# A change to a kernel

A Trainium2 kernel in raw Bass. Each change is traced through the code before it is run; then its result is given, and at the end why.

## The inputs

From the reference program:

~~~python
D_MODEL = 2048
BATCH = 1
SEQ = 256
DEPTH = 1
CHUNK = 64
D_MIX = D_MODEL
D_A = D_MIX // 2
D_B = D_MIX // 4
D_C = D_MIX - D_A - D_B
CONV_A = 3
GMLP_BLOCK = 128
HEADS_B = 4
HEAD_DIM_B = D_B // HEADS_B
CONV_C = 31
D_IN = 3 * D_A + 2 * D_B + 2 * D_C
N_EXPERTS = 32
N_GROUPS = 8
EXPERTS_PER_GROUP = N_EXPERTS // N_GROUPS
TOP_K = 2
D_EXPERT = D_MODEL // 4
MOE_BLOCK = 256
LN_EPS = 1e-5
DEEPNORM_ALPHA = (2 * DEPTH) ** 0.25
DEEPNORM_BETA = (8 * DEPTH) ** -0.25
kernel_name = "hybrid_conv_gmlp_conformer_grouped_moe_deepnorm"
_drawn_inputs = setup_inputs
def setup_inputs(seed: int = 0) -> dict:
    key = jax.random.key(seed)
    ks = jax.random.split(key, 24)
    L, D, E, F = DEPTH, D_MODEL, N_EXPERTS, D_EXPERT
    nrm = lambda k, shape, scale: jax.random.normal(k, shape, jnp.float32) * scale
    return {
        "x": nrm(ks[0], (BATCH, SEQ, D), 1.0),
        "ln_in_g": 1.0 + nrm(ks[1], (D,), 0.02),
        "ln_in_b": nrm(ks[2], (D,), 0.02),
        "w_in": nrm(ks[3], (L, D, D_IN), D ** -0.5),
        "conv_a": nrm(ks[4], (L, CONV_A, D_A), CONV_A ** -0.5),
        "gate_ws": nrm(ks[5], (L, HEADS_B, GMLP_BLOCK, GMLP_BLOCK), GMLP_BLOCK ** -0.5),
        "gate_bs": 1.0 + nrm(ks[6], (L, HEADS_B, GMLP_BLOCK), 0.1),
        "ln_v_g": 1.0 + nrm(ks[7], (L, D_B), 0.02),
        "ln_v_b": nrm(ks[8], (L, D_B), 0.02),
        "conv_c": nrm(ks[9], (L, CONV_C, D_C), CONV_C ** -0.5),
        "conv_c_b": nrm(ks[10], (L, D_C), 0.02),
        "ln_c_g": 1.0 + nrm(ks[11], (L, D_C), 0.02),
        "ln_c_b": nrm(ks[12], (L, D_C), 0.02),
        "w_out": nrm(ks[13], (L, D_MIX, D), DEEPNORM_BETA * D_MIX ** -0.5),
        "ln1_g": 1.0 + nrm(ks[14], (L, D), 0.02),
        "ln1_b": nrm(ks[15], (L, D), 0.02),
        "w_router": nrm(ks[16], (D, E), D ** -0.5),
        "b_router": nrm(ks[17], (E,), 0.01),
        "w1": nrm(ks[18], (L, E, D, F), D ** -0.5),
        "w3": nrm(ks[19], (L, E, D, F), D ** -0.5),
        "w2": nrm(ks[20], (L, E, F, D), DEEPNORM_BETA * F ** -0.5),
        "ln2_g": 1.0 + nrm(ks[21], (L, D), 0.02),
        "ln2_b": nrm(ks[22], (L, D), 0.02),
    }
def setup_inputs(seed=0):
    import zlib
    import numpy as np
    out = dict(_drawn_inputs(seed))
    spreads = {}
    factors = {'ln_v_g': 8.0,
     'ln_v_b': 14.447,
     'conv_c_b': 3.38,
     'ln_c_g': 13.762,
     'ln_c_b': 8.0,
     'ln2_g': 7.641,
     'ln2_b': 7.818}
    for name, (base, spread) in spreads.items():
        noise = np.random.default_rng([zlib.crc32(name.encode()), seed]).standard_normal(out[name].shape)
        drawn = base * np.exp(spread * noise) if base else spread * noise
        out[name] = __import__('jax').numpy.asarray(drawn.astype(out[name].dtype))
    for name, factor in factors.items():
        out[name] = (out[name] * factor).astype(out[name].dtype)
    return out
~~~

## The kernel

This version passes the check below. Parts that the changes do not touch are left out, as marked.

~~~python
from contextlib import ExitStack
import concourse.bass as bass
from concourse import mybir
P = 128
F32 = mybir.dt.float32
F32R = mybir.dt.float32r
I32 = mybir.dt.int32
ALU = mybir.AluOpType
ACT = mybir.ActivationFunctionType
AX_X = mybir.AxisListType.X
EPS = 1e-5
ALPHA = 2.0 ** 0.25
FAR = 1e30
def hybrid_layer(nc, x, ln_in_g, ln_in_b, w_in, conv_a, gate_ws, gate_bs, ln_v_g, ln_v_b,
                 conv_c, conv_c_b, ln_c_g, ln_c_b, w_out, ln1_g, ln1_b, w_router, b_router,
                 w1, w3, w2, ln2_g, ln2_b, out):
    _, SEQ, D = x.shape
    TT = SEQ // P
    KT = D // P
    TAPS_A, D_A = conv_a.shape[1:]
    TAPS_C, D_C = conv_c.shape[1:]
# ... lines 22 to 27 left out
    CW = 512
    CT = CW // P
    NG, GE = 8, 4
    CAP = 64
    BLOCKS = SEQ // CAP
# ... lines 33 to 40 left out
    HALF = KT // 2
    SPLIT_FILLS = 32
    COMBINED = (4, 2)
# ... lines 44 to 47 left out
    PAD_A, PAD_C = TAPS_A - 1, TAPS_C - 1
    assert TT == 2 and BLK == P and D_A == 2 * CW and D_B == D_C == CW and HEADS == CT
    assert TWO * STEP_UNITS % SLOTS == 0 and PAIRS % TWO == 0
    UNIT = 4
    UNITS = KT // UNIT
    U_LEN = UNIT * CW
    UNIT_FLOATS = 2 * U_LEN
    assert UNIT_FLOATS == HALF * CW == TT * D
    N_UNITS = N_MIX * UNITS
    SPLITS = 3
    PRODUCTS = ((0, 0), (0, 1), (1, 0))
    GROUPS = KT // 4
# ... lines 60 to 66 left out
    assert len(in_cols) == N_IN
    with ExitStack() as ctx:
        def sb(name, shape, dt=F32):
            return ctx.enter_context(nc.sbuf_tensor(name, shape, dt))
        def sem(name):
            return ctx.enter_context(nc.semaphore(name))
        def aligned():
            return (nc.sbuf_base + 31) // 32 * 32
        ring_at = aligned()
# ... lines 76 to 79 left out
        c_at = aligned()
        area_c = sb("area_c", [P, KT, SEQ])
        d_at = aligned()
        area_d = sb("area_d", [P, KT, SEQ])
        area_g = sb("area_g", [P, 2, D])
        psum = ctx.enter_context(nc.psum_tensor("psum", [P, 8, CW], F32))
        raw_bytes = 4 * 2 * UNIT_FLOATS
        w_high = [nc.alloc_sbuf_tensor_at(f"w_high{b}", [P, UNIT, CW], F32R, offset=ring_at + raw_bytes + 4 * U_LEN * b)
                  for b in range(SPLITS)]
        w_low = [nc.alloc_sbuf_tensor_at(f"w_low{q}", [P, UNIT, CW], F32R, offset=ring_at + 4 * U_LEN * q)
                 for q in range(UNITS)]
# ... lines 91 to 96 stand in the diff
        flat_a = area_a[:].rearrange("p t d -> p (t d)")
        flat_g = area_g[:].rearrange("p t d -> p (t d)")
        def quarter(flat, n):
            return flat[:, n * CT * SEQ:(n + 1) * CT * SEQ]
        plain = quarter(flat_a, 0).rearrange("p (c s) -> p c s", c=CT)
        sigm = quarter(flat_a, 1).rearrange("p (c s) -> p c s", c=CT)
        work = quarter(flat_a, 2).rearrange("p (c s) -> p c s", c=CT)
        v_rows = quarter(flat_a, 3).rearrange("p (k c) -> p k c", k=2)
        u_cm = quarter(flat_g, 0).rearrange("p (c s) -> p c s", c=CT)
        v_tm = quarter(flat_g, 1).rearrange("p (t c) -> p t c", t=TT)
        yc = quarter(flat_g, 2).rearrange("p (c s) -> p c s", c=CT)
        gate_shift = quarter(flat_g, 3)[:, 0:HEADS * BLK].rearrange("p (h i) -> p h i", h=HEADS)
        at = 0
        smalls = []
        for parts, width in ((CT, PAD_C + SEQ), (CT, PAD_A + SEQ), (1, CW), (CT, ROWS), (HEADS, BLK), (HEADS, BLK),
# ... lines 112 to 114 left out
        assert at <= UNIT_FLOATS
        glu, gated_x, rows_all, chan, ws_raw, ws_t, ln_all = smalls
        tile_sums = glu
        ln_rows = ln_all[0:2 * KT, 0, :]
        rows = rows_all[0:ROWS, 0, :]
        ln_chan = sb("ln_chan", [P, 4, KT])
        gain = sb("gain", [P, 2, KT])
# ... lines 122 to 124 left out
        before = sb("before", [P, P])
# ... lines 126 to 134 left out
        c_rstd = sb("c_rstd", [P, 2, SEQ])
# ... lines 136 to 141 left out
        flat_d = area_d[:].rearrange("p k s -> p (k s)")
        y_sb = flat_d[:, 0:NC * CW].rearrange("p (b d) -> p b d", b=NC)
        y_high, y_low = (nc.alloc_sbuf_tensor_at(f"y_{name}", [P, 2, CW], F32R, offset=d_at + 4 * 2 * CW * i)
                         for i, name in enumerate(("high", "low")))
# ... lines 146 to 149 left out
        router_w = sb("router_w", [P, 2 * KT * E])
        w_rt, w_scaled = (router_w[:, n * KT * E:(n + 1) * KT * E].rearrange("p (k e) -> p k e", k=KT)
# ... lines 152 to 158 left out
        gathered = area_c[:].rearrange("p k s -> p (k s)")[:, 0:KT * P].rearrange("p (k s) -> p k s", k=KT)
        hidden_t_2 = area_c[:].rearrange("p k s -> p (k s)")[:, KT * P:KT * P + CW].rearrange("p (f s) -> p f s", f=FT)
        one_hot_t_2 = nc.alloc_sbuf_tensor_at("one_hot_t_2", [P, TT, P], F32R, offset=c_at + 4 * (KT * P + CW))
# ... lines 162 to 177 left out
        in_high, in_low = sem("in_high_ready"), sem("in_low_ready")
        consts = sem("consts_ready")
        units_done = sem("units_done")
        experts_done = sem("expert_units_done")
        drained = [sem(f"psum_drained{i}") for i in range(3)]
        extra_ready, extra_drained = sem("extra_ready"), sem("extra_drained")
        dve_step = sem("dve_step")
        var_ready, root_ready = sem("var_ready"), sem("root_ready")
        scale_ready, normed, stats_done = sem("norm_scale_ready"), sem("normed"), sem("stats_done")
        h0_ready, vn_ready, conv_c_step = sem("h0_ready"), sem("vn_ready"), sem("conv_c_step")
        z_ready, z_used, y_b_done = sem("z_ready"), sem("z_used"), sem("y_b_done")
        c_summed = sem("c_tiles_summed")
        c_mean, c_sq, c_var, c_varused, c_norm, yc_done = (
            sem(n) for n in ("c_mean_ready", "c_squares_ready", "c_var_ready", "c_var_used", "c_normed", "y_c_done"))
        conv_step = sem("conv_a_step")
        x1_ready, rows_scaled = sem("scaled_x1_ready"), sem("ln1_rows_scaled")
        rows_spread, first_sums, s_rows = sem("ln1_rows_spread"), sem("first_tile_sums"), sem("ln1_rows_loaded")
        tile0_done, part_ready, part_kept = sem("first_tile_products_done"), sem("logit_part_ready"), sem("logit_part_kept")
        normed_late = sem("second_half_normed")
        w_sums_ready, rows_summed, rows_kept = sem("w_sums_ready"), sem("rows_summed"), sem("rows_kept")
        r_turned, r_kept, logits_fixed = sem("sums_turned"), sem("sums_kept"), sem("logits_fixed")
        logits_ready, probs_ready, picks_ready, ranks_ready = (
            sem(n) for n in ("logits_ready", "probs_ready", "picks_ready", "ranks_ready"))
        flag_ready = sem("flag_ready")
# ... lines 202 to 212 left out
        def slot_of(m):
            assert m not in HELD
# ... lines 215 to 218 left out
            return 16 * sum(2 if i < SPLIT_FILLS else 1
                            for i in range(m + 1) if i not in HELD and slot_of(i) == slot_of(m))
        SPREAD_BANK = 6
        def quarter_of(m, r):
            if m == HELD[1]:
                return flat_a[:, r * D:(r + 1) * D]
            if m == HELD[0]:
# ... lines 226 to 233 stand in the diff
            return row.partition_broadcast(P)
        def group_of(g, t):
            half, r = divmod(g, 2)
            rows_of = area_a[:, t, half * D // 2:(half + 1) * D // 2].rearrange("p (s k) -> p k s", s=P)
            return (area_b[:, t, g * CW:(g + 1) * CW].rearrange("p (k s) -> p k s", k=UNIT),
                    rows_of[:, r * UNIT:(r + 1) * UNIT])
        block = ctx.enter_context(nc.Block())
        @block.sync
        def _(sp):
            for t in range(TT):
                sp.dma_start(area_a[:, t, :], x[0, t * P:(t + 1) * P, :]).then_inc(s_x[t], 16)
                if t == 0:
                    for r, src in enumerate((ln_in_g, ln_in_b)):
                        sp.dma_start(ln_rows[r * KT:(r + 1) * KT, :],
# ... lines 248 to 269 left out
            def load_quarter(m, r):
                sp.dma_start(quarter_of(m, r), half_matrix(m % STEP_UNITS, m // STEP_UNITS)[:, r * D:(r + 1) * D]).then_inc(
                    held_loaded[HELD.index(m)] if m in HELD else loaded[slot_of(m)], 16)
            ahead = {UNITS * N_IN + 4 + i: at for i, at in enumerate(((2, 0), (2, 1), (7, 1), (0, 0), (0, 1), (1, 0), (1, 1)))}
            for u in range(N_UNITS):
# ... lines 275 to 279 left out
                if u >= UNITS:
                    sp.wait_ge(units_done, u - UNITS + 1)
                sp.dma_start(raw_unit(u), src.rearrange("(q k p) c -> q p k c", q=UNITS, p=P)[q]).then_inc(
                    raw_loaded[q], 16)
                if u == UNITS * (N_IN + 2) - 1:
                    load_norm_rows()
                    sp.wait_ge(y_b_done, 1)
                    sp.wait_ge(yc_done, CT)
                    sp.wait_ge(drained[0], 4)
                if u in ahead:
                    load_quarter(*ahead[u])
                if u == UNITS - 1:
# ... lines 292 to 295 left out
                    for r, src in enumerate((ln1_g[0], ln1_b[0])):
                        sp.dma_start(ln_rows[r * KT:(r + 1) * KT, :], src.rearrange("(k p) -> k p", p=P)).then_inc(s_ln, 16)
# ... lines 298 to 308 left out
            for freed, quarters in ((UNITS - 3, ((3, 0),)), (UNITS - 2, ((3, 1), (6, 0), (6, 1))),
                                    (UNITS - 1, ((4, 0), (5, 0))), (UNITS, ((4, 1), (5, 1), (7, 0), (HELD[0], 0), (HELD[0], 1)))):
                sp.wait_ge(units_done, N_UNITS - UNITS + freed)
# ... lines 312 to 379 left out
            for t in range(TT):
                for h in range(2):
                    sp.wait_ge(y_out, 2 * t + h + 1)
                    cols = slice(h * D // 2, (h + 1) * D // 2)
# ... lines 384 to 386 left out
        def _(pool):
# ... lines 388 to 399 left out
            nc.gpsimd.memset(gated_x[:, :, 0:PAD_A], 0.0).then_inc(consts, 1)
            pool.wait_ge(consts, 8)
            nc.gpsimd.memset(ws_t[P // 2:P, :, 0:BLK // 2], 0.0).then_inc(consts, 1)
            def input_low(k):
                pool.wait_ge(in_high, TT * k + 1)
                tiles = slice(4 * k, 4 * k + 4)
                nc.gpsimd.tensor_tensor(in_part[1][:, tiles, 0:P], area_d[:, tiles, 0:P],
                                        in_part[0][:, tiles, 0:P].bitcast(F32), ALU.subtract).then_inc(in_low_pool, 1)
# ... lines 408 to 411 left out
            nc.gpsimd.tensor_scalar(rows_1, rows_1, ALPHA, None, ALU.mult).then_inc(rows_scaled, 1)
        CONSTS = 9
        @block.tensor
        def _(pe):
            pe.wait_ge(consts, CONSTS)
            def turn_rows(ready, t):
                for g in range(KT // 4):
# ... lines 419 to 426 left out
            pe.transpose(psum[:, 7, 0:2 * KT], ln_rows, ident[0:2 * KT, 0:2 * KT]).then_inc(ln_turned, 1)
            def keep_clock(n, bank):
                for _ in range(n):
                    pe.matmul(psum[:, bank, 0:2 * TT * CAP], ones[:], slot_no[:].rearrange("p t s -> p (t s)"),
                              start=True, stop=True)
            keep_clock(5, 4)
            turn_rows(normed, 0)
            pe.wait_ge(ln_chan_ready, 1)
            turn_rows(normed, 1)
            pe.wait_ge(h_cm_ready[0], 1)
            keep_clock(4, 0)
            def unit(u):
# ... lines 439 to 448 stand in the diff
                    if n == 0:
                        pe.wait_ge(in_high, TT * (q + 1))
                        pe.wait_ge(in_low_pool, q + 1)
                        pe.wait_ge(in_low, q + 1)
                    for k in range(UNIT):
                        kk = UNIT * q + k
                        for c in range(CT):
                            for a, b in PRODUCTS:
                                mm = pe.matmul(o[:, c, :], w[a][:, k, c * P:(c + 1) * P], in_part[b][:, kk, :],
                                               start=kk == 0 and a + b == 0 and c % 2 == 0,
                                               stop=kk == KT - 1 and a == 1, skip_group_check=True)
                    mm.then_inc(units_done, 1)
                    if q in after:
                        after[q]()
            def tokens(n, after=()):
                after = dict(after)
                if n >= 3:
                    pe.wait_ge(drained[n % 3], n // 3)
                o = chunk_psum(n)
                for q in range(UNITS):
                    w = unit(UNITS * n + q)
                    if n == N_IN:
                        pe.wait_ge(in_high, TT * KT // 4 + (1 if q == 0 else UNITS))
                        pe.wait_ge(in_low, GROUPS + (1 if q == 0 else UNITS))
                    by_tile = n >= N_IN and q == UNITS - 1
                    order = [(k, t) for k in range(UNIT) for t in range(TT)]
                    if by_tile:
                        order.sort(key=lambda at: at[1])
                    for k, t in order:
                        kk = UNIT * q + k
                        for a, b in PRODUCTS:
                            mm = pe.matmul(o[:, t, :], in_part[a][:, kk, t * P:(t + 1) * P], w[b][:, k, :],
                                           start=kk == 0 and a + b == 0, stop=kk == KT - 1 and a == 1)
                        if by_tile and (k, t) == (UNIT - 1, 0):
                            mm.then_inc(tile0_done, 1)
                    mm.then_inc(units_done, 1)
                    for job, c in after.get(q, ()):
# ... lines 486 to 488 left out
            for c in range(CT):
# ... lines 490 to 492 left out
            pe.transpose(psum[:, 6, CT * ROWS:CT * ROWS + 2 * KT], ln_rows,
                         ident[0:2 * KT, 0:2 * KT]).then_inc(extra_ready, 1)
            pe.wait_ge(s_ws, 16)
            for h in range(HEADS):
                mm = pe.transpose(psum[:, 7, h * P:(h + 1) * P], ws_raw[:, h, :], ident[:])
            mm.then_inc(extra_ready, 1)
            channels(1)
            tokens(2)
# ... lines 501 to 507 stand in the diff
                                   start=True, stop=True)
            mm.then_inc(z_ready, 1)
            channels(5)
# ... lines 511 to 517 stand in the diff
                pe.wait_ge(c_sq, 1)
                pe.matmul(psum[:, 7, 0:SEQ], mean_w[:], tile_sums[:, 2, 0:SEQ], start=True, stop=True).then_inc(c_var, 1)
            channels(8, {0: mean_c, 2: variance_c})
            channels(9)
            pe.wait_ge(w_sums_ready, 1)
            pe.matmul(psum[:, 6, 0:2 * E], ones[:], w_sums.rearrange("p r e -> p (r e)"),
                      start=True, stop=True).then_inc(rows_summed, 1)
            def turn_sums(c):
# ... lines 526 to 531 left out
                for t in range(TT):
                    if t == 0:
                        pe.wait_ge(first_sums, c + 1)
                    else:
                        if c == NC - 1:
                            fold_part()
                        pe.wait_ge(drained[n % 3], n // 3 + 1)
                    for j in range(CT):
# ... lines 540 to 542 left out
            def logits_part(c):
                if c == 0:
                    pe.wait_ge(drained[2], 4)
                pe.wait_ge(r_kept, TT * (c + 1))
                for j in range(CT):
                    mm = pe.matmul(psum[j * E:(j + 1) * E, 4, 0:SEQ], w_scaled[:, CT * c + j, :],
                                   area_d[:, CT * c + j, :], start=c == 0, stop=c == NC - 2, skip_group_check=True)
                if c == NC - 2:
                    mm.then_inc(part_ready, 1)
            def fold_part():
                pe.wait_ge(part_kept, 1)
                for t in range(TT):
                    pe.matmul(psum[:, 5, t * E:(t + 1) * E], logit_part[:, t * P:(t + 1) * P], fold[:],
                              start=t == 0, stop=False, skip_group_check=True)
            def logits_rest():
                for t in range(TT):
                    pe.wait_ge(r_kept, TT * (NC - 1) + t + 1)
                    for k in range(KT - CT, KT):
                        mm = pe.matmul(psum[:, 5, t * E:(t + 1) * E], area_d[:, k, t * P:(t + 1) * P],
                                       w_scaled[:, k, :], start=False, stop=k == KT - 1, skip_group_check=True)
# ... lines 563 to 582 left out
            pe.matmul(psum[:, 1, 0:2 * E], before[:], picks, start=True, stop=False, skip_group_check=True)
            pe.matmul(psum[:, 1, 2 * E:3 * E], ones[:], picks[:, 0:E], start=False, stop=False, skip_group_check=True)
            pe.matmul(psum[:, 1, E:3 * E], ones[:], picks, start=False, stop=True,
                      skip_group_check=True).then_inc(ranks_ready, 1)
# ... lines 587 to 593 left out
            def arrived(m):
                pair = (m // 2 * 2, m // 2 * 2 + 1)
                if m % 2 == 0:
                    for n in pair:
                        if n in HELD:
                            pe.wait_ge(held_loaded[HELD.index(n)], 16 * 2)
                        else:
                            pe.wait_ge(loaded[slot_of(n)], arrivals(n))
                elif LATE <= m < LATE + 6:
                    pe.wait_ge(second_rows[(m - LATE) // 2], 16 * 2)
                return [[quarter_of(n, r) for r in range(2)] for n in pair]
            def arrived_again(i2, n):
                fills = TWO * STEP_UNITS // SLOTS
                pair = (n // 2 * 2, n // 2 * 2 + 1)
                if n % 2 == 0:
                    for one in pair:
                        pe.wait_ge(loaded_again[one % SLOTS], 16 * fills * (i2 - PAIRS // TWO) + 16 * (one // SLOTS + 1))
                return [[slots[one % SLOTS][:, r * D:(r + 1) * D] for r in range(2)] for one in pair]
            def combine(it, c):
# ... lines 613 to 617 left out
                for t in range(TT):
                    bank = COMBINED[c % 2] + t
                    pe.matmul(psum[:, bank, :], one_hot_t[:, t, :], y_high[:, c % 2, :], start=True, stop=False)
                    mm = pe.matmul(psum[:, bank, :], one_hot_t[:, t, :], y_low[:, c % 2, :], start=False, stop=True)
                mm.then_inc(comb_ready, 1)
            def combine_apart(it, c):
# ... lines 624 to 628 left out
                for t in range(TT):
                    bank = 2 * (c % 2) + t
                    pe.matmul(psum[:, bank, :], one_hot_t_2[:, t, :], y_high[:, c % 2, :], start=True, stop=False)
# ... lines 632 to 640 left out
            def unit_products(it, s, halves_of, behind, first=False, row=None, units=range(2 * UNITS)):
                for j in units:
# ... lines 643 to 645 left out
                    for k in range(UNIT):
                        kk = UNIT * (j % UNITS) + k
# ... lines 648 to 791 left out
        def _(act):
# ... lines 793 to 795 left out
            def normalise_tile(t):
                act.wait_ge(scale_ready, t + 1)
                for h in range(2):
                    cols = slice(h * D // 2, (h + 1) * D // 2)
                    act.activation(area_b[:, t, cols], area_a[:, t, cols], ACT.Identity,
                                   scale=rstd[:, t, 2:3], bias=rstd[:, t, 3:4]).then_inc(normed, 1)
            def normalise_group(g):
                for t in range(TT):
                    dst, src = group_of(g, t)
                    act.activation(dst, src, ACT.Identity,
# ... lines 806 to 808 left out
            def high(u):
                act.wait_ge(raw_loaded[u % UNITS], 16 * (u // UNITS + 1))
                if u >= SPLITS:
                    act.wait_ge(units_done, u - SPLITS + 1)
                act.activation(w_high[u % SPLITS][:], raw_unit(u), ACT.Copy).then_inc(high_ready, 1)
            def input_plain(g):
                t, k = divmod(4 * g, KT)
                act.wait_ge(extra_ready, g + 1)
                for j in range(4):
                    ins = act.activation(area_d[:, k + j, t * P:(t + 1) * P], psum[:, g, j * P:(j + 1) * P],
# ... lines 819 to 821 left out
            def input_high(g):
                t, k = divmod(4 * g, KT)
                e, n = brought[g]
                act.wait_ge(h_cm_ready[e], n + 1)
                at = slice(k, k + 4), slice(t * P, (t + 1) * P)
                act.activation(in_part[0][:, at[0], at[1]], area_d[:, at[0], at[1]], ACT.Copy).then_inc(in_high, 1)
            root(1, slice(0, 1))
            normalise_tile(0)
            act.wait_ge(ln_turned, 1)
            act.activation(ln_chan[:, 0:2], psum[:, 7, 0:2 * KT].rearrange("p (r k) -> p r k", r=2),
                           ACT.Copy).then_inc(ln_chan_ready, 1)
            act.wait_ge(ln_chan_ready, 1)
            root(2, slice(1, 2))
            normalise_tile(1)
            input_high(0)
            high(0)
            input_high(4)
            for q in range(1, GROUPS):
# ... lines 840 to 842 left out
                if q < SPLITS:
                    high(q)
# ... lines 845 to 849 left out
            def keep_small():
                act.wait_ge(extra_ready, TT * KT // 4 + 1)
                act.activation(chan[:], psum[:, 6, 0:CT * ROWS].rearrange("p (c r) -> p c r", c=CT),
                               ACT.Copy).then_inc(extra_drained, 1)
                act.activation(ln_chan[:, 2:4], psum[:, 6, CT * ROWS:CT * ROWS + 2 * KT].rearrange(
                    "p (r k) -> p r k", r=2), ACT.Copy).then_inc(extra_drained, 1)
                act.wait_ge(extra_ready, TT * KT // 4 + 2)
                wsp = psum[:, 7, :].rearrange("p (h i) -> p h i", h=HEADS)
                act.activation(ws_t[0:P // 2], wsp[0:P // 2], ACT.Copy)
                act.activation(ws_t[P // 2:P, :, BLK // 2:], wsp[P // 2:P, :, BLK // 2:],
                               ACT.Copy).then_inc(extra_drained, 1)
            def after_chunk(n):
                act.wait_ge(units_done, UNITS * (n + 1))
                if n == 0:
# ... lines 864 to 876 stand in the diff
                for c in range(CT):
                    act.activation(area_d[:, 12 + c, :], yc[:, c, :], ACT.Silu,
                                   scale=chan[:, c, TAPS_C + 1:TAPS_C + 2],
                                   bias=chan[:, c, TAPS_C + 2:TAPS_C + 3]).then_inc(yc_done, 1)
            def output_high(q):
                act.wait_ge(units_done, UNITS * (N_IN - 1) + q + 1)
                if q == 0:
                    act.wait_ge(drained[0], 3)
                elif q == 1:
                    act.wait_ge(drained[0], 4)
                elif q == 2:
                    act.wait_ge(y_b_done, 1)
                else:
                    act.wait_ge(yc_done, CT)
                rows_q = slice(4 * q, 4 * q + 4)
                act.activation(in_part[0][:, rows_q, :], area_d[:, rows_q, :], ACT.Copy).then_inc(in_high, 1)
            def keep_sums(c):
                for t in range(TT):
                    act.wait_ge(r_turned, TT * c + t + 1)
                    act.activation(area_d[:, CT * c:CT * (c + 1), t * P:(t + 1) * P],
                                   psum[:, 6 + t, :].rearrange("p (j s) -> p j s", j=CT),
                                   ACT.Copy).then_inc(r_kept, 1)
            for u in range(1, N_UNITS):
                if u >= SPLITS:
                    high(u)
# ... lines 902 to 905 left out
                if u == 4 * UNITS:
                    root(3, slice(0, TT))
# ... lines 908 to 917 left out
                if u == UNITS * N_IN + 2:
                    act.wait_ge(rows_summed, 1)
                    act.activation(logit_rows, psum[:, 6, 0:2 * E].rearrange("p (r e) -> p r e", r=2),
                                   ACT.Copy).then_inc(rows_kept, 1)
# ... lines 922 to 930 left out
            act.activation(logit_part, psum[:, 4, 0:SEQ], ACT.Copy).then_inc(part_kept, 1)
            keep_sums(3)
            root(4, slice(0, TT))
# ... lines 934 to 946 left out
            def keep_y_high(it, c, close=False):
# ... lines 948 to 950 left out
                act.activation(y_high[:, c % 2, :], psum[:, 4 + c, :], ACT.Copy).then_inc(y_high_ready, 1)
            def keep_slot_gates(it):
                act.wait_ge(slot_gates_ready, it + 1)
                act.activation(slot_gate[0:CAP], psum[0:CAP, 3, 0:1], ACT.Copy)
                act.activation(slot_gate[CAP:P], psum[CAP:P, 3, 1:2], ACT.Copy).then_inc(slot_gates_kept, 1)
            def keep_turned(it, hidden_to, one_hot_to):
                act.wait_ge(ht_ready, it + 1)
                act.activation(hidden_to, psum[:, 0, :].rearrange("p (f s) -> p f s", f=FT),
                               ACT.Copy).then_inc(ht_drained, 1)
                act.wait_ge(gt_ready, it + 1)
                act.activation(one_hot_to[:], psum[:, 1, 0:TT * P].rearrange("p (t s) -> p t s", t=TT),
                               ACT.Copy).then_inc(gt_drained, 1)
# ... lines 963 to 976 left out
            def last_step():
# ... lines 978 to 984 left out
                for c in range(NC):
                    keep_y_high(it - 1, c)
                    if c == 1:
                        act.wait_ge(gt_ready, PAIRS)
                        act.activation(one_hot_t_2[:], halves(psum[:, 0, 0:TT * P]), ACT.Copy).then_inc(gt_drained, 1)
                act.wait_ge(half_turned, 1)
                act.activation(hidden_t_2[:, 0:FT // 2], halves(psum[:, 0, 0:FT // 2 * P]), ACT.Copy).then_inc(half_kept, 1)
                act.wait_ge(ht_ready, PAIRS)
                act.activation(hidden_t_2[:, FT // 2:FT], halves(psum[:, 1, 0:FT // 2 * P]),
                               ACT.Copy).then_inc(ht_drained, 1)
# ... lines 995 to 1012 left out
            root(5, slice(0, TT))
        @block.vector
        def _(dve):
            v = nc.vector
            steps = [0]
            def link(ins):
                steps[0] += 1
                ins.then_inc(dve_step, 1)
                dve.wait_ge(dve_step, steps[0])
            def variance(t):
                v.tensor_scalar(rstd[:, t, 0], mv[:, t, 1], EPS, None, ALU.add).then_inc(var_ready, 1)
# ... lines 1024 to 1026 left out
            def norm_scale(n, one):
                inverse_root(n, one)
                v.scalar_tensor_tensor(out=rstd[:, one, 3], in0=mv[:, one, 0], scalar=-1.0, in1=rstd[:, one, 2],
                                       op0=ALU.mult, op1=ALU.mult).then_inc(scale_ready, one.stop - one.start)
            def scale_shift(t, h):
                dve.wait_ge(s_g, 32)
                cols = slice(h * D // 2, (h + 1) * D // 2)
                dst = area_b[:, t, cols]
                dve.wait_ge(normed, 2 * t + h + 1)
                link(v.tensor_tensor(dst, dst, area_g[:, 0, cols], ALU.mult))
                v.tensor_tensor(dst, dst, area_g[:, 1, cols], ALU.add).then_inc(h0_ready, 1)
            for t in range(TT):
                dve.wait_ge(s_x[t], 16)
                for c in range(NC):
                    link(v.bn_stats(stats[:, t, c, :], area_a[:, t, c * CW:(c + 1) * CW]))
                    if t == 1 and c == 0:
                        norm_scale(1, slice(0, 1))
                link(v.bn_aggr(mv[:, t, :], stats[:, t]))
                variance(slice(t, t + 1))
            norm_scale(2, slice(1, 2))
            dve.wait_ge(ln_chan_ready, 1)
            def input_low(q):
                tiles = slice(4 * q, 4 * q + 4)
                dve.wait_ge(in_high, TT * (q + 1))
                v.tensor_tensor(in_part[1][:, tiles, P:SEQ], area_d[:, tiles, P:SEQ],
                                in_part[0][:, tiles, P:SEQ].bitcast(F32), ALU.subtract).then_inc(in_low, 1)
            def input_plain(g):
                t, k = divmod(4 * g, KT)
                dve.wait_ge(extra_ready, g + 1)
                for j in range(4):
                    ins = v.tensor_scalar(area_d[:, k + j, t * P:(t + 1) * P],
                                          psum[:, g, j * P:(j + 1) * P], ln_chan[:, 0, k + j:k + j + 1],
                                          ln_chan[:, 1, k + j:k + j + 1], ALU.mult, ALU.add)
                ins.then_inc(h_cm_ready[0], 1)
            def low(u):
                dve.wait_ge(high_ready, u + 1)
                v.tensor_tensor(w_low[u % UNITS][:], raw_unit(u), w_high[u % SPLITS][:].bitcast(F32),
# ... lines 1064 to 1066 left out
            low(0)
# ... lines 1068 to 1070 left out
            low(1)
            input_low(2)
            low(2)
            input_low(3)
            def glu_product():
                dve.wait_ge(drained[0], 1)
                dve.wait_ge(drained[1], 1)
                dve.wait_ge(consts, CONSTS)
                dve.wait_ge(extra_drained, 3)
                dve.wait_ge(h0_ready, 2 * TT)
                link(v.tensor_tensor(glu[:, :, PAD_C:], plain, sigm, ALU.mult))
            def conv_c_taps(first, end):
                for k in range(first, end):
                    for c in range(CT):
                        if k >= 1:
                            dve.wait_ge(conv_c_step, (k - 1) * CT + c + 1)
                        tap = chan[:, c, k:k + 1]
                        src = glu[:, c, k:k + SEQ]
                        if k == 0:
                            ins = v.tensor_scalar(yc[:, c, :], src, tap, chan[:, c, TAPS_C:TAPS_C + 1],
                                                  ALU.mult, ALU.add)
                        else:
                            ins = v.scalar_tensor_tensor(out=yc[:, c, :], in0=src, scalar=tap, in1=yc[:, c, :],
                                                         op0=ALU.mult, op1=ALU.add)
                        ins.then_inc(conv_c_step, 1)
            v_ps = chunk_psum(2)
            def v_statistics():
                dve.wait_ge(units_done, 3 * UNITS)
# ... lines 1099 to 1101 left out
                variance(slice(0, TT))
            def v_normalise():
                inverse_root(3, slice(0, TT))
                link(v.tensor_scalar(v_tm[:, 0, :], v_ps[:, 0, :], mv[:, 0, 0:1], rstd[:, 0, 2:3],
                                     ALU.subtract, ALU.mult))
                v.tensor_scalar(v_tm[:, 1, :], v_ps[:, 1, :], mv[:, 1, 0:1], rstd[:, 1, 2:3],
                                ALU.subtract, ALU.mult).then_inc(drained[2], 1)
                dve.wait_ge(drained[2], 1)
                dve.wait_ge(s_vrow, 16 * 3)
# ... lines 1111 to 1119 stand in the diff
                dve.wait_ge(drained[0], 2)
                v.tensor_tensor(area_d[:, 8:12, :], work, u_cm, ALU.mult).then_inc(y_b_done, 1)
            def add_tiles(src, first, summed):
                pair = tile_sums[:, first:first + 2, 0:SEQ]
                link(v.tensor_tensor(pair, src[:, 0:2, :], src[:, 2:4, :], ALU.add))
                v.tensor_tensor(pair[:, 0, :], pair[:, 0, :], pair[:, 1, :], ALU.add).then_inc(summed, 1)
            def sum_c():
                dve.wait_ge(conv_c_step, TAPS_C * CT)
                add_tiles(yc, 0, c_summed)
            def norm_c_difference():
                dve.wait_ge(c_mean, 1)
                mean = psum[:, 6:7, 0:SEQ].to_broadcast([P, CT, SEQ])
                link(v.tensor_tensor(yc, yc, mean, ALU.subtract))
                link(v.tensor_tensor(sigm, yc, yc, ALU.mult))
                add_tiles(sigm, 2, c_sq)
            def norm_c():
                dve.wait_ge(c_var, 1)
                v.tensor_scalar(c_rstd[:, 0, :], psum[:, 7, 0:SEQ], EPS, None, ALU.add).then_inc(c_varused, 1)
                dve.wait_ge(root_ready, 4)
                link(v.reciprocal(c_rstd[:, 0, :], c_rstd[:, 1, :]))
                v.tensor_tensor(yc, yc, c_rstd[:, 0:1, :].to_broadcast([P, CT, SEQ]), ALU.mult).then_inc(c_norm, 1)
            def router_weights():
                dve.wait_ge(s_rt, 16)
                dve.wait_ge(extra_drained, 2)
                for dst, r in ((w_scaled, 2), (w_rt, 3)):
                    by = ln_chan[:, r, :].unsqueeze(2).to_broadcast([P, KT, E])
                    link(v.tensor_tensor(dst, w_rt, by, ALU.mult))
                link(v.tensor_reduce(w_sums[:, 0, :], w_scaled.rearrange("p k e -> p e k"), AX_X, ALU.add))
                v.tensor_reduce(w_sums[:, 1, :], w_rt.rearrange("p k e -> p e k"), AX_X,
                                ALU.add).then_inc(w_sums_ready, 1)
            def gated_input(a):
# ... lines 1151 to 1157 stand in the diff
                first = CT * TAPS_A * a
                for k in range(begin, end):
                    for c in range(CT):
                        if k >= 1:
                            dve.wait_ge(conv_step, first + (k - 1) * CT + c + 1)
                        tap = chan[:, c, ROW_A + TAPS_A * a + k:ROW_A + TAPS_A * a + k + 1]
                        src = gated_x[:, c, k:k + SEQ]
                        if k == 0:
                            ins = v.tensor_scalar(work[:, c, :], src, tap, None, ALU.mult)
                        else:
                            ins = v.scalar_tensor_tensor(out=work[:, c, :], in0=src, scalar=tap, in1=work[:, c, :],
                                                         op0=ALU.mult, op1=ALU.add)
                        ins.then_inc(conv_step, 1)
            def gate_a(a):
# ... lines 1172 to 1179 stand in the diff
                v.tensor_tensor(in_part[1][:, tiles, :], area_d[:, tiles, :], in_part[0][:, tiles, :].bitcast(F32),
                                ALU.subtract).then_inc(in_low, 1)
            def residual(n):
                cols = slice((n - N_IN) * CW, (n - N_IN + 1) * CW)
                for t in range(TT):
                    if t == 0:
                        dve.wait_ge(tile0_done, n - N_IN + 1)
                    else:
                        dve.wait_ge(units_done, UNITS * (n + 1))
                    v.scalar_tensor_tensor(out=area_a[:, t, cols], in0=area_b[:, t, cols], scalar=ALPHA,
                                           in1=chunk_psum(n)[:, t, :], op0=ALU.mult, op1=ALU.add).then_inc(
                                               first_sums if t == 0 else drained[n % 3], 1)
                    if t == 0:
                        dve.wait_ge(first_sums, n - N_IN + 1)
                    else:
                        dve.wait_ge(drained[n % 3], n // 3 + 1)
# ... lines 1196 to 1198 left out
            link(v.tensor_reduce(fold[:], ident[:].rearrange("p (j e) -> p e j", e=E), AX_X, ALU.add))
            low(3)
            scale_shift(0, 0)
            low(4)
            scale_shift(0, 1)
            low(5)
            scale_shift(1, 0)
            low(6)
            scale_shift(1, 1)
            low(7)
            low(8)
            router_weights()
            low(9)
            low(10)
            glu_product()
            conv_c_taps(0, 1)
            low(11)
            conv_c_taps(1, 3)
            low(12)
            conv_c_taps(3, 5)
            low(13)
            conv_c_taps(5, 7)
            low(14)
            v_statistics()
            low(15)
            conv_c_taps(7, 8)
            low(16)
# ... lines 1226 to 1231 stand in the diff
            for i in range(3):
                low(23 + i)
                conv_c_taps(18 + 2 * i, 20 + 2 * i)
            low(26)
            gated_input(0)
            conv_a_taps(0, 0, 1)
            low(27)
            conv_a_taps(0, 1, 3)
            low(28)
            conv_c_taps(24, 26)
            low(29)
            conv_c_taps(26, 28)
            low(30)
            gate_a(0)
            conv_c_taps(28, 29)
            low(31)
            conv_c_taps(29, TAPS_C)
            low(32)
# ... lines 1250 to 1255 stand in the diff
            low(37)
            norm_c()
            low(38)
            gated_input(1)
            conv_a_taps(1, 0, 1)
            low(39)
            conv_a_taps(1, 1, 3)
            low(40)
            low_output(0, 0)
            low(41)
# ... lines 1266 to 1269 left out
            for n in range(N_IN, N_MIX):
                for u in range(UNITS * n + 2, min(UNITS * n + 6, N_UNITS)):
                    low(u)
                residual(n)
            variance(slice(0, TT))
            norm_scale(5, slice(0, TT))
# ... lines 1276 to 1282 left out
            for t in range(TT):
                link(v.scalar_tensor_tensor(out=logit_bias[:, t * E:(t + 1) * E], in0=logit_rows[:, 0, :],
                                            scalar=rstd[:, t, 3:4], in1=logit_rows[:, 1, :],
                                            op0=ALU.mult, op1=ALU.add))
            dve.wait_ge(logits_ready, 1)
            for t in range(TT):
                ins = v.scalar_tensor_tensor(out=small[:, t * E:(t + 1) * E], in0=psum[:, 5, t * E:(t + 1) * E],
                                             scalar=rstd[:, t, 2:3], in1=logit_bias[:, t * E:(t + 1) * E],
                                             op0=ALU.mult, op1=ALU.add)
# ... lines 1292 to 1296 left out
            link(v.tensor_tensor(t2(sel), t2(probs), b_rt[:].unsqueeze(1).to_broadcast([P, TT, E]), ALU.add))
# ... lines 1298 to 1308 left out
            link(v.tensor_reduce(g4(wins), beats, AX_X, ALU.add))
            link(v.scalar_tensor_tensor(out=small, in0=wins, scalar=GE - 2.5, in1=sel, op0=ALU.is_ge, op1=ALU.mult))
            scores, first, scratch = (rt_2[:, 2 * TT * E + n * NGT:2 * TT * E + (n + 1) * NGT] for n in range(3))
            link(v.tensor_reduce(scores, g4(small), AX_X, ALU.add))
# ... lines 1313 to 1317 left out
            link(v.tensor_tensor(c3, c3, group_key[:], ALU.mult))
            link(v.tensor_reduce(best, c3, AX_X, ALU.max))
            link(v.tensor_tensor(d3, c3, by_tile, ALU.is_equal))
            v.scalar_tensor_tensor(out=g4(picks), in0=g4(wins), scalar=GE - 2.5,
                                   in1=first.unsqueeze(2).to_broadcast([P, NGT, GE]),
                                   op0=ALU.is_ge, op1=ALU.mult).then_inc(picks_ready, 1)
# ... lines 1324 to 1330 left out
            link(v.scalar_tensor_tensor(out=rank[:, :, 0:E], in0=t2(psum[:, 1, 0:TT * E]), scalar=1.0, in1=t2(picks),
                                        op0=ALU.add, op1=ALU.mult))
            place(0, 0)
            for g in range(UNITS // 2, UNITS):
                for t in range(TT):
                    dst, src = group_of(g, t)
                    v.tensor_scalar(dst, src, rstd[:, t, 2:3], rstd[:, t, 3:4], ALU.mult, ALU.add).then_inc(
# ... lines 1338 to 1340 left out
            link(v.tensor_tensor(small, probs, picks, ALU.mult))
            v.tensor_scalar(overflow[:], best[:, 0:1], float(CAP), None, ALU.is_gt).then_inc(flag_ready, 1)
            dve.wait_ge(flag_ready, 1)
            link(v.tensor_reduce(best, t2(small), AX_X, ALU.add))
            link(v.reciprocal(best, best))
            for b in range(BLOCKS + 1):
                ins = v.tensor_tensor(gate[:, :, b * E:(b + 1) * E], t2(small),
                                      best.unsqueeze(2).to_broadcast([P, TT, E]), ALU.mult)
            ins.then_inc(gates_done, 1)
            for b in range(1, BLOCKS + 1):
                link(v.tensor_scalar(rank[:, :, b * E:(b + 1) * E], rank[:, :, 0:E], -1.0 * CAP * b, None, ALU.add))
# ... lines 1352 to 1355 left out
            def hide(it, last=False):
# ... lines 1357 to 1362 left out
                for h in range(2):
                    cols = slice(h * CW // 2, (h + 1) * CW // 2)
# ... lines 1365 to 1376 left out
            def keep_combined(c, at):
# ... lines 1378 to 1380 left out
                v.tensor_scalar(area_a[:, 1, cols], psum[:, at + 1, :], 1.0, None, ALU.mult).then_inc(comb_added, 1)
            def add_combined(it, c, at, done=False, fresh=False):
# ... lines 1383 to 1387 left out
                v.tensor_tensor(area_a[:, 1, cols], area_a[:, 1, cols], psum[:, at + 1, :],
                                ALU.add).then_inc(comb_added, 1)
# ... lines 1390 to 1393 left out
            def add_last(c):
                dve.wait_ge(comb_ready, NC * (PAIRS - 1) + c + 1)
                cols = slice(c * CW, (c + 1) * CW)
                for t in range(TT):
                    v.tensor_tensor(area_a[:, t, cols], area_a[:, t, cols], psum[:, 2 * (c % 2) + t, :],
                                    ALU.add).then_inc(comb_added if t == TT - 1 else first_added, 1)
# ... lines 1400 to 1482 left out
            for m in range(2 * TT):
# ... lines 1484 to 1490 left out
                v.scalar_tensor_tensor(out=area_b[:, t, cols], in0=area_b[:, t, cols], scalar=rstd[:, t, 2:3],
                                       in1=ln2_shift[:, cols], op0=ALU.mult, op1=ALU.add).then_inc(y_out, 1)
# ... lines 1493 to 1511 left out
~~~

## The check

Each version is built for the chip and then run in the instruction-level simulator with its race detector on. The run must end, and the outputs must be finite and agree with the reference within bounds. A version can fail by a data race, a semaphore race, a deadlock, NaN or inf, wrong values, a read of memory that it has not written, or a refusal by the build. The simulator fills memory that was never written with NaN and refuses most reads of bytes that still belong to an earlier tile. The race detector takes semaphore waits and drains, with what follows from them, as order. Queue order serves between TensorE's matmuls and transposes, except in the row-tile case below; on another engine it does not order a compute instruction's write after an earlier compute instruction's read, whatever the distance. It also counts as data races, when nothing orders them, two engines on one PSUM bank and 32-partition quadrant, reads included; two matmuls from different row tiles of one tiling mode into one bank and quadrant; and two Pool instructions in which different Q7 cores both read or both write the same 16 partitions, the cores being counted from each operand's start partition. A wait on an engine's compute instruction covers its earlier compute instructions. Most reads of SBUF or PSUM bytes last written under another tensor's name are refused, padding included.

## Change 1, to the kernel above

~~~diff
--- before.py
+++ after.py
@@ -91,6 +91,10 @@
         in_part = [nc.alloc_sbuf_tensor_at("in_high", [P, KT, SEQ], F32R, offset=c_at),
                    nc.alloc_sbuf_tensor_at("in_low", [P, KT, SEQ], F32R, offset=ring_at + raw_bytes + 4 * U_LEN * SPLITS)]
         assert raw_bytes + 4 * (U_LEN * SPLITS + KT * SEQ) <= 4 * 5 * UNIT_FLOATS
+        low_at = ring_at + raw_bytes + 4 * U_LEN * SPLITS
+        APART = (c_at - low_at) // (4 * SEQ)
+        assert APART * 4 * SEQ == c_at - low_at
+        in_both = nc.alloc_sbuf_tensor_at("in_both", [P, APART + KT, SEQ], F32R, offset=low_at)
         def raw_unit(u):
             u = u % UNITS
             return ring[:, u // 2, (u % 2) * U_LEN:(u % 2 + 1) * U_LEN].rearrange("p (k c) -> p k c", k=UNIT)
@@ -226,8 +230,13 @@
                 return (flat_d[:, 0:D], area_c[:].rearrange("p k s -> p (k s)")[:, KT * P:KT * P + D])[r]
             return slots[slot_of(m)][:, r * D:(r + 1) * D]
         def chunk_psum(n):
-            b = 2 * (n % 3)
+            assert n not in WIDE
+            b = 6 if n == 4 else 2 * (n % 3)
             return psum[:, b:b + 2, :]
+        WIDE = {3: 0, 5: 0, 6: 4, 7: 0}
+        def wide_psum(n):
+            banks = psum[:, WIDE[n]:WIDE[n] + CT, :]
+            return banks[:, :, 0:SEQ], banks[:, :, SEQ:2 * SEQ]
         def channel_psum(n):
             return chunk_psum(n).rearrange("p b (c s) -> p (b c) s", s=SEQ)
         def spread(row):
@@ -439,10 +448,36 @@
                 pe.wait_ge(high_ready, u + 1)
                 pe.wait_ge(low_ready, u + 1)
                 return w_high[u % SPLITS], w_low[u % UNITS]
+            def wide_channels(n, after):
+                for q in range(UNITS):
+                    high, low = unit(UNITS * n + q)
+                    for k in range(UNIT):
+                        kk = UNIT * q + k
+                        for c in range(CT):
+                            chan_cols = slice(c * P, (c + 1) * P)
+                            bank = psum[:, WIDE[n] + c, :]
+                            pe.matmul(bank.rearrange("p (r s) -> p r s", r=2), high[:, k, chan_cols],
+                                      in_both[:, kk:kk + APART + 1:APART, :], start=kk == 0, stop=False,
+                                      skip_group_check=True)
+                            mm = pe.matmul(bank[:, 0:SEQ], low[:, k, chan_cols], in_part[0][:, kk, :], start=False,
+                                           stop=kk == KT - 1, skip_group_check=True)
+                    mm.then_inc(units_done, 1)
+                    if q in after:
+                        after[q]()
             def channels(n, after=()):
                 after = dict(after)
-                if n >= 3:
-                    pe.wait_ge(drained[n % 3], n // 3)
+                if n == 3:
+                    pe.wait_ge(drained[0], 1)
+                    pe.wait_ge(drained[1], 1)
+                elif n == 4:
+                    pe.wait_ge(extra_drained, 3)
+                elif n == 6:
+                    pe.wait_ge(z_used, 1)
+                    pe.wait_ge(drained[1], 2)
+                elif n > 4:
+                    pe.wait_ge(drained[(n - 2) % 3], (n - 2) // 3 + 1)
+                if n in WIDE:
+                    return wide_channels(n, after)
                 o = channel_psum(n)
                 for q in range(UNITS):
                     w = unit(UNITS * n + q)
@@ -501,7 +536,7 @@
             channels(3)
             channels(4)
             pe.wait_ge(vn_ready, 1)
-            z = psum[:, 6:8, :].rearrange("p b (h s) -> p (b h) s", s=SEQ)
+            z = psum[:, 4:6, :].rearrange("p b (h s) -> p (b h) s", s=SEQ)
             for h in range(HEADS):
                 for t in range(TT):
                     mm = pe.matmul(z[:, h, t * P:(t + 1) * P], v_tm[:, t, h * P:(h + 1) * P], ws_t[:, h, :],
@@ -511,7 +546,7 @@
             channels(6)
             channels(7)
             def mean_c():
-                pe.wait_ge(z_used, 1)
+                pe.wait_ge(drained[0], 3)
                 pe.wait_ge(c_summed, 1)
                 pe.matmul(psum[:, 6, 0:SEQ], mean_w[:], tile_sums[:, 0, 0:SEQ], start=True, stop=True).then_inc(c_mean, 1)
             def variance_c():
@@ -864,13 +899,8 @@
                     act.activation(plain, channel_psum(n), ACT.Copy).then_inc(drained[0], 1)
                 elif n == 1:
                     act.activation(sigm, channel_psum(n), ACT.Sigmoid).then_inc(drained[1], 1)
-                elif n == 3:
-                    act.activation(u_cm, channel_psum(n), ACT.Copy).then_inc(drained[0], 1)
-                elif n == 4 or n == 7:
-                    if n == 4:
-                        act.wait_ge(conv_c_step, CT)
-                    else:
-                        act.wait_ge(drained[2], 2)
+                elif n == 4:
+                    act.wait_ge(conv_c_step, CT)
                     act.activation(plain, channel_psum(n), ACT.Copy).then_inc(drained[1], 1)
             def silu_c():
                 act.wait_ge(c_norm, 1)
@@ -1111,9 +1141,13 @@
                 link(v.tensor_tensor(v_tm, v_tm, v_rows[:, 0:1, :].to_broadcast([P, TT, CW]), ALU.mult))
                 v.tensor_tensor(v_tm, v_tm, v_rows[:, 1:2, :].to_broadcast([P, TT, CW]),
                                 ALU.add).then_inc(vn_ready, 1)
+            def add_parts(n, dst):
+                one, other = wide_psum(n)
+                dve.wait_ge(units_done, UNITS * (n + 1))
+                return v.tensor_tensor(dst, one, other, ALU.add)
             def gate_b():
                 dve.wait_ge(z_ready, 1)
-                z = psum[:, 6:8, :].rearrange("p b (h s) -> p (b h) s", s=SEQ)
+                z = psum[:, 4:6, :].rearrange("p b (h s) -> p (b h) s", s=SEQ)
                 link(v.tensor_tensor(work[:, :, 0:P], z[:, :, 0:P], gate_shift, ALU.add))
                 v.tensor_tensor(work[:, :, P:SEQ], z[:, :, P:SEQ], gate_shift, ALU.add).then_inc(z_used, 1)
                 dve.wait_ge(z_used, 1)
@@ -1151,7 +1185,10 @@
                 n = N_FIRST + 3 * a
                 dve.wait_ge(units_done, UNITS * (n + 2))
                 dve.wait_ge(drained[1], 2 + a)
-                v.tensor_tensor(gated_x[:, :, PAD_A:], plain, channel_psum(n + 1), ALU.mult).then_inc(drained[2], 1)
+                if a == 0:
+                    link(add_parts(n + 1, gated_x[:, :, PAD_A:]))
+                v.tensor_tensor(gated_x[:, :, PAD_A:], plain, gated_x[:, :, PAD_A:] if a == 0 else channel_psum(n + 1),
+                                ALU.mult).then_inc(drained[2], 1)
                 dve.wait_ge(drained[2], 2 + a)
                 dve.wait_ge(y_b_done, 1)
             def conv_a_taps(a, begin, end):
@@ -1172,8 +1209,10 @@
                 n = N_FIRST + 3 * a + 2
                 dve.wait_ge(conv_step, CT * TAPS_A * (a + 1))
                 dve.wait_ge(units_done, UNITS * (n + 1))
-                v.tensor_tensor(area_d[:, CT * a:CT * (a + 1), :], work, channel_psum(n),
-                                ALU.mult).then_inc(drained[0], 1)
+                dst = area_d[:, CT * a:CT * (a + 1), :]
+                if a == 0:
+                    link(add_parts(n, dst))
+                v.tensor_tensor(dst, work, dst if a == 0 else channel_psum(n), ALU.mult).then_inc(drained[0], 1)
             def low_output(q, turn):
                 dve.wait_ge(in_high, TT * KT // 4 + turn + 1)
                 tiles = slice(4 * q, 4 * q + 4)
@@ -1226,6 +1265,8 @@
             v_normalise()
             for i in range(5):
                 low(17 + i)
+                if i == 1:
+                    add_parts(3, u_cm).then_inc(drained[0], 1)
                 conv_c_taps(8 + 2 * i, 10 + 2 * i)
             low(22)
             gate_b()
@@ -1250,6 +1291,7 @@
             sum_c()
             low(33)
             low(34)
+            add_parts(7, plain).then_inc(drained[1], 1)
             low(35)
             norm_c_difference()
             low(36)
~~~

### Trace

1. The hunks in order.
 - a: `in_both`, F32R, `[P, APART + KT, SEQ]` at `low_at`, laid over `in_low`, what lies between, and `in_high`.
 - b: `chunk_psum` sends n=4 to banks 6-7; `WIDE` gives 3, 5 and 7 banks 0-3 and 6 banks 4-7; `wide_psum` splits each bank into two halves.
 - c: `wide_channels`, and new waits in `channels` on `drained`, `extra_drained` and `z_used`.
 - d: `z` moves to banks 4-5 in PE and DVE; `mean_c` waits `drained[0]` at 3.
 - e: ACT loses the copies for n=3 and n=7.
 - f: DVE gains `add_parts`, used for n=3, 5, 6 and 7 into `u_cm`, `gated_x`, `area_d` and `plain`.

2. Geometry. `UNIT_FLOATS` is 4096 and `U_LEN` is 2048. `raw_bytes` is 32768, and three splits take 24576, so `low_at` is `ring_at` + 57344. `in_low` has 16 rows of 1024 bytes, ending at `ring_at` + 73728, inside the 81920 of the passing assert. The lines between the ring and `c_at` are left out, so APART cannot be formed for certain; suppose that its assert holds. Row kk is then `in_low` row kk, and row kk + APART is `in_high` row kk. The slice `kk:kk + APART + 1:APART` has two rows; for kk=15 the last index is APART + 15, within APART + 16. The addresses are right.

3. Arithmetic. For kk=0 the first matmul puts high × in_low in columns 0:256 and high × in_high in 256:512. The second adds low × in_high to columns 0:256. These are the three `PRODUCTS`, and the sum of the halves is the chunk. Each c has its own bank, so `start=kk == 0` clears only that bank's bits. The moving operand is 2 × 256 = 512 columns, the matmul limit. This closes.

4. PSUM reuse.
 - n=3 (banks 0-3) waits `drained[0]` and `drained[1]` at 1: chunks 0 and 1 are copied out.
 - n=4 (6-7) waits `extra_drained` at 3, the last copy in `keep_small`.
 - `z` (4-5) follows `vn_ready`, which follows `drained[2]` for `v_ps`.
 - n=5 waits `drained[0]` at 2, from `add_parts(3, u_cm)`.
 - n=6 (4-7) waits `z_used` and `drained[1]` at 2, the ACT copy of n=4.
 - n=7 waits `drained[2]` at 2, from `gated_input(0)`, whose linked add read chunk 5.
 - n=8 (4-5) waits `drained[0]` at 3, from `gate_a(0)`.
 - n=9 (0-1) waits `drained[1]` at 3, from `add_parts(7)`. `mean_c` also waits `drained[0]` at 3 before bank 6.
 The last counts match the unchanged `tokens` formulas: n=10 wants `drained[1]` at 3, and n=11 wants `drained[2]` at 3. No bank conflict is found.

5. Can a moved wait close a cycle? `add_parts(3)` stands after `low(18)` and needs 16 units done, whose weights end at `low(15)`. Chunk 5 starts at unit 20, after that. `gate_b` follows `low(22)` and needs `z_ready`, which follows unit 19. `gated_input(0)` needs 24 units and follows `low(26)`. `gate_a(0)` needs 28 and follows `low(30)`. `add_parts(7)` needs 32 and follows `low(34)`; chunk 9 needs it only at unit 36. No cycle appears in the printed lines.

6. SBUF reuse and semaphores. Does `add_parts(3, u_cm)` overwrite `area_g` before `scale_shift` has read it? `glu_product` waits `h0_ready` at `2 * TT`, so no. Does `add_parts(7, plain)` pass the read in `gated_input(0)`? That function ends by waiting `drained[2]` at 2, so no. `drained[1]` gets its third increment from DVE after a wait for 2, and `drained[0]` its second after a wait for 1. Both are ordered. The intermediate sums in `gated_x` and `area_d` are linked before being read in place.

7. Is `v.tensor_tensor(dst, one, other, ALU.add)` legal? Both inputs are slices of `psum`. The Trainium skill's page on PSUM says a VectorE instruction may take at most one tensor input from PSUM, and that trn2 reads the second as zeros without an error. `other` is high × in_high, the main product, so `u_cm` would hold only the small corrections. This is a fault. The page describes it as silent, so it points to wrong values rather than to a certain build refusal; no printed line shows a builder check.

8. Who writes `in_both` under its own name? The writers are ACT's `act.activation(in_part[0][...], ...)`, under `in_high`, and the two `input_low` functions, on Pool and DVE, and DVE's `low_output`, under `in_low`. The diff adds no write to `in_both`, and unchanged lines cannot name it. The first read is at n=3, kk=0: `in_both[:, kk:kk + APART + 1:APART, :]`, whose bytes were last written as `in_low` and `in_high`. The check refuses most reads of bytes last written under another tensor's name. The older overlays are used otherwise in the printed lines: `w_high`, `w_low`, `y_high` and `one_hot_t_2` are written and read under their own names. The refusal is therefore certain on every schedule.

9. Order of the two faults. The read of `in_both` occurs in the first matmul of chunk 3. The two-PSUM add comes only after all four units of that chunk, by `dve.wait_ge(units_done, UNITS * (n + 1))`. In a run the refused read is met first. Only a build-time refusal of the two-PSUM add would precede it, and that is not shown.

10. Weighing: banks, counts and order close. Two faults remain, the aliased read through `in_both` and the two PSUM inputs of `add_parts`. The forecast is a refused read of bytes belonging to another tensor at the start of chunk 3, with a build refusal over the PSUM operands as the main alternative.

Verdict before the run: it reads memory that it has not written, or goes out of bounds (chance of passing: 4 in 100).

### Result

The version was refused by the build.

~~~text
AssertionError: tensor_tensor: in0 and in1 cannot both be in PSUM; an instruction reads at most one non-scalar input from PSUM (copy one to SBUF first)
  line 1551, in kernel: hybrid_layer(nc, *args)
  line 1044, in hybrid_layer: @block.vector
  line 1269, in _: add_parts(3, u_cm).then_inc(drained[0], 1)
  line 1147, in add_parts: return v.tensor_tensor(dst, one, other, ALU.add)
~~~

## Trying a fix

Step 7 found it: in `add_parts`, in0 `one` and in1 `other` are both PSUM slices; `add_parts(3, u_cm)` is merely the first call built. One part must reach SBUF first. Step 8's aliased read of `in_both` is mended too, by writing both inputs under that name.

~~~diff
--- before.py
+++ after.py
@@ -89,6 +89,4 @@
         w_low = [nc.alloc_sbuf_tensor_at(f"w_low{q}", [P, UNIT, CW], F32R, offset=ring_at + 4 * U_LEN * q)
                  for q in range(UNITS)]
-        in_part = [nc.alloc_sbuf_tensor_at("in_high", [P, KT, SEQ], F32R, offset=c_at),
-                   nc.alloc_sbuf_tensor_at("in_low", [P, KT, SEQ], F32R, offset=ring_at + raw_bytes + 4 * U_LEN * SPLITS)]
         assert raw_bytes + 4 * (U_LEN * SPLITS + KT * SEQ) <= 4 * 5 * UNIT_FLOATS
         low_at = ring_at + raw_bytes + 4 * U_LEN * SPLITS
@@ -96,4 +94,5 @@
         assert APART * 4 * SEQ == c_at - low_at
         in_both = nc.alloc_sbuf_tensor_at("in_both", [P, APART + KT, SEQ], F32R, offset=low_at)
+        in_part = [in_both[:, APART:APART + KT, :], in_both[:, 0:KT, :]]
         def raw_unit(u):
             u = u % UNITS
@@ -1145,5 +1144,6 @@
                 one, other = wide_psum(n)
                 dve.wait_ge(units_done, UNITS * (n + 1))
-                return v.tensor_tensor(dst, one, other, ALU.add)
+                link(v.tensor_scalar(dst, one, 1.0, None, ALU.mult))
+                return v.tensor_tensor(dst, dst, other, ALU.add)
             def gate_b():
                 dve.wait_ge(z_ready, 1)
~~~

Each DVE instruction now reads one PSUM tensor, and `link` orders the copy into `dst` before the add. All four calls share the cure. Writers and readers of the inputs now use `in_both` at unchanged addresses, so the refused read should go too. The count rises only in `dve_step`, which `steps` follows. Left-out uses of `in_part`, and how the detector treats the long step between the two rows, remain the main risks; passing is likely. Chance of passing: 80 in 100.

The patched version passed the check.

The run confirms that the patched version passes the check; it was not run on a chip. The patch cures the operand fault: one PSUM part is copied to SBUF, linked, then added, so each sum is unchanged. It adds one DVE instruction and one wait in each of the four `add_parts` calls. The `in_both` hunk was not tested alone, so its need is not proven.

## Why change 1 failed

The rule that decides the case is that a VectorE instruction takes at most one tensor input from PSUM. It comes from the builder's assertion, and the Trainium skill's page on PSUM states the same limit. Before change 1 no chunk was added from two PSUM parts: each channel chunk had one finished sum, which was read as the single PSUM operand.

On a chip. The build refuses this version, so no program exists and nothing reaches a chip.

The trace in hindsight. Step 7 found the exact line and rule, then ranked it wrongly: "The page describes it as silent, so it points to wrong values rather than to a certain build refusal". That took an account of the hardware as evidence that the builder has no check. Step 9 repeats it: a build refusal "is not shown". Step 10 and the verdict carry the wrong order on, with the build refusal only as "the main alternative".

The check says that each version is built and then run, and names a refusal by the build as a failure. Both operands are plainly `psum` when `tensor_tensor` is called, so an operand rule can stop the kernel before any read is simulated. An illegal operand should have ranked above a refused read.

Step 8's fault, reading `in_both` over bytes written as `in_high` and `in_low`, was never reached, so no run shows that refusal. Its "certain on every schedule" claimed too much, because the build stopped before any read was simulated. The patched version does not have it, because `in_part = [in_both[:, APART:APART + KT, :], in_both[:, 0:KT, :]]` writes and reads under one name. The counts in steps 4 to 6 hold on recount.

To carry over. When a change adds a VectorE instruction with two tensor inputs, check which memory each comes from; if both are slices of PSUM the build refuses it, and that precedes any fault met while the program runs.
